# A change to a kernel

A Trainium2 kernel in Tile. Each change is traced through the code before it is run; then its result is given, and at the end why.

## The inputs

From the reference program:

~~~python
D_MODEL = 1024
BATCH = 1
SEQ = 512
DEPTH = 1
HEAD_DIM = 64
RWKV_HEADS = 8
ATTN_HEADS = 8
RWKV_WIDTH = RWKV_HEADS * HEAD_DIM
ATTN_WIDTH = ATTN_HEADS * HEAD_DIM
D_MIX = RWKV_WIDTH + ATTN_WIDTH
DECAY_RANK = 64
ICLR_RANK = 64
MOBA_BLOCK = 256
MOBA_TOPK = 3
Q_CHUNK = 32
RMS_EPS = 1e-6
GN_EPS = 64e-5
NEG = -1e30
N_RWKV_COLS = 3 * RWKV_WIDTH + DECAY_RANK + ICLR_RANK
N_ATTN_COLS = 3 * ATTN_WIDTH
D_IN_PROJ = N_RWKV_COLS + N_ATTN_COLS + D_MIX
RWKV_SPLITS = (RWKV_WIDTH, 2 * RWKV_WIDTH, 3 * RWKV_WIDTH, 3 * RWKV_WIDTH + DECAY_RANK)
kernel_name = "hymba_rwkv7_moba_alibi_sandwich"
_drawn_inputs = setup_inputs
def setup_inputs(seed: int = 0) -> dict:
    key = jax.random.key(seed)
    ks = jax.random.split(key, 16)
    L, D = DEPTH, D_MODEL
    nrm = jax.random.normal
    return {
        "x": nrm(ks[0], (BATCH, SEQ, D), jnp.float32),
        "g_pre": 1.0 + 0.05 * nrm(ks[1], (L, D), jnp.float32),
        "w_in": nrm(ks[2], (L, D, D_IN_PROJ), jnp.float32) * D ** -0.5,
        "tshift_mu": jax.random.uniform(ks[3], (L, N_RWKV_COLS), jnp.float32),
        "w0": jax.random.uniform(ks[4], (L, RWKV_WIDTH), jnp.float32, -6.0, 1.0),
        "w2": nrm(ks[5], (L, DECAY_RANK, RWKV_WIDTH), jnp.float32) * 0.5 * DECAY_RANK ** -0.5,
        "a0": 0.1 * nrm(ks[6], (L, RWKV_WIDTH), jnp.float32),
        "a2": nrm(ks[7], (L, ICLR_RANK, RWKV_WIDTH), jnp.float32) * 0.5 * ICLR_RANK ** -0.5,
        "k_k": 0.85 + 0.05 * nrm(ks[8], (L, RWKV_WIDTH), jnp.float32),
        "k_a": 1.0 + 0.05 * nrm(ks[9], (L, RWKV_WIDTH), jnp.float32),
        "r_k": 0.1 * nrm(ks[10], (L, RWKV_HEADS, HEAD_DIM), jnp.float32),
        "lnx_w": 1.0 + 0.05 * nrm(ks[11], (L, RWKV_WIDTH), jnp.float32),
        "lnx_b": 0.02 * nrm(ks[12], (L, RWKV_WIDTH), jnp.float32),
        "w_out": nrm(ks[13], (L, D_MIX, D), jnp.float32) * D_MIX ** -0.5,
        "g_post": 1.0 + 0.05 * nrm(ks[14], (L, D), jnp.float32),
    }
def setup_inputs(seed=0):
    import zlib
    import numpy as np
    out = dict(_drawn_inputs(seed))
    spreads = {}
    factors = {'w2': 3.408, 'lnx_b': 4.393}
    for name, (base, spread) in spreads.items():
        noise = np.random.default_rng([zlib.crc32(name.encode()), seed]).standard_normal(out[name].shape)
        drawn = base * np.exp(spread * noise) if base else spread * noise
        out[name] = __import__('jax').numpy.asarray(drawn.astype(out[name].dtype))
    for name, factor in factors.items():
        out[name] = (out[name] * factor).astype(out[name].dtype)
    return out
~~~

## The kernel

This version passes the check below. Lines that stand in the diff are not repeated here, as marked.

~~~python
import math
from contextlib import ExitStack
import concourse.bass as bass
import concourse.tile as tile
from concourse import mybir
from concourse.masks import make_identity
from concourse._compat import with_exitstack
F32 = mybir.dt.float32
F32R = mybir.dt.float32r
AF = mybir.ActivationFunctionType
ALU = mybir.AluOpType
AX = mybir.AxisListType
PSUM = bass.MemoryType.PSUM
DRAM = bass.MemoryType.DRAM
# ... lines 15 to 23 stand in the diff
GN_EPS = 64e-5
NEG = -1e30
HALF_DECAY = 0.5 * math.exp(-0.5)
MU, W0, A0, KK, KA, LNW, LNB, RK, GP = 0, 13, 17, 21, 25, 29, 33, 37, 41
NPRM = 49
@with_exitstack
def hybrid_layer(ctx, tc, x, g_pre, w_in, tshift_mu, w0, w2, a0, a2, k_k, k_a, r_k,
                 lnx_w, lnx_b, w_out, g_post, out):
    nc = tc.nc
# ... lines 33 to 70 stand in the diff
    bones = cst.tile([128, 128], F32, name="bones")
# ... lines 72 to 87 stand in the diff
    nc.vector.memset(eps[:, 0:1], RMS_EPS)
    nc.vector.memset(eps[:, 1:2], GN_EPS)
    dist = cst.tile([128, T], F32, name="dist")
    nc.gpsimd.iota(dist, pattern=[[1, T]], base=128 - T, channel_multiplier=-1,
                   allow_small_or_imprecise_dtypes=True)
# ... lines 93 to 99 stand in the diff
    nc.vector.tensor_scalar(omm, prm[:, MU:MU + 13], -1.0, 1.0, ALU.mult, ALU.add)
    hprm = cst.tile([128, 16], F32, name="hprm")
    nc.vector.tensor_scalar(hprm[:, 0:8], prm[:, W0:W0 + 8], 0.5, None, ALU.mult)
    nc.vector.tensor_scalar(hprm[:, 8:12], prm[:, KA:KA + 4], 0.5, None, ALU.mult)
# ... lines 104 to 140 stand in the diff
            for k in range(KT):
                nc.tensor.matmul(ps, w[:, k * 128:(k + 1) * 128], h[:, k, :], start=(n == 0), stop=(n == 23))
                n += 1
        return ps
    def shifted(c0, m, name):
        ps = proj(c0)
        t = t2(name)
# ... lines 148 to 160 stand in the diff
        thw = t2("thw")
        nc.scalar.activation(thw, ps, AF.Tanh, scale=0.5, bias=hprm[:, p:p + 1])
        ps = mps("ps_za")
        nc.tensor.matmul(ps, lora[64:128, 128 * p:128 * p + 128], wa[64:128, :], start=True, stop=True)
        tha = t2("tha")
# ... lines 166 to 390 stand in the diff
                nc.scalar.activation(PT[:, 0:n], ps[:, 0:n], AF.Copy)
            ps = mps("ps_o")
# ... lines 393 to 485 stand in the diff
def kernel(**inputs):
    import numpy as _np
    import concourse.bacc as _bacc
    import concourse.tile as _tile
    from concourse import mybir as _mybir
    from concourse.bass_utils import run_bass_kernel_spmd as _run
    nc = _bacc.Bacc("TRN2", target_bir_lowering=False, num_devices=1)
    arrays, args = {}, []
    for name in _INS:
        a = _np.ascontiguousarray(inputs[name])
        arrays[f"in_{name}_dram"] = a
        args.append(nc.dram_tensor(f"in_{name}_dram", a.shape, _mybir.dt.from_np(a.dtype), kind="ExternalInput").ap())
    for i, (shape, dtype) in enumerate(_OUTS):
        dt = _mybir.dt.from_np(_np.dtype(dtype))
        args.append(nc.dram_tensor(f"out_{i}_dram", shape, dt, kind="ExternalOutput").ap())
    with _tile.TileContext(nc) as tc:
        hybrid_layer(tc, *args)
    r = _run(nc, [arrays], core_ids=[0])
    got = tuple(r.results[0][f"out_{i}_dram"] for i in range(len(_OUTS)))
    return got[0]
~~~

## The check

Each version is built for the chip and then run in the instruction-level simulator with its race detector on. The run must end, and the outputs must be finite and agree with the reference within bounds. A version can fail by a data race, a semaphore race, a deadlock, NaN or inf, wrong values, a read of memory that it has not written, or a refusal by the build. The simulator fills memory that was never written with NaN and refuses most reads of bytes that still belong to an earlier tile. Tile gives a tile its slot at its first write; tiles of one tag take their slots in the order in which the code first writes them, while other ready work may be reordered; a deadlock over slots is found when the kernel is built. The race detector takes semaphore waits and drains, with what follows from them, as order. Queue order serves between TensorE's matmuls and transposes, except in the row-tile case below; on another engine it does not order a compute instruction's write after an earlier compute instruction's read, whatever the distance. It also counts as data races, when nothing orders them, two engines on one PSUM bank and 32-partition quadrant, reads included; two matmuls from different row tiles of one tiling mode into one bank and quadrant; and two Pool instructions in which different Q7 cores both read or both write the same 16 partitions, the cores being counted from each operand's start partition. A wait on an engine's compute instruction covers its earlier compute instructions. Most reads of SBUF or PSUM bytes last written under another tensor's name are refused, padding included.

## Change 1, to the kernel above

~~~diff
--- before.py
+++ after.py
@@ -15,9 +15,10 @@
 T = 512
 D = 1024
 HD = 64
-C = 32
+C = 64
 NCH = T // C
 NP = 4
+NH = 8
 KT = D // 128
 NB = T // 128
 RMS_EPS = 1e-6
@@ -33,38 +34,38 @@
     cst = ctx.enter_context(tc.tile_pool(name="cst", bufs=1))
     big = ctx.enter_context(tc.tile_pool(name="big", bufs=1))
     wp = ctx.enter_context(tc.tile_pool(name="wp", bufs=2))
-    tp = ctx.enter_context(tc.tile_pool(name="tp", bufs=12))
+    tp = ctx.enter_context(tc.tile_pool(name="tp", bufs=6))
     sm = ctx.enter_context(tc.tile_pool(name="sm", bufs=2))
-    dr = ctx.enter_context(tc.tile_pool(name="dr", bufs=2, space=DRAM))
+    dr = ctx.enter_context(tc.tile_pool(name="dr", bufs=1, space=DRAM))
     pp = ctx.enter_context(tc.tile_pool(name="pp", bufs=2, space=PSUM))
     pm = ctx.enter_context(tc.tile_pool(name="pm", bufs=3, space=PSUM))
     pc = ctx.enter_context(tc.tile_pool(name="pc", bufs=3, space=PSUM))
-    slots = {n: big.tile([128, 2048], F32, tag=n, name=n) for n in
-             ("AR0", "AR1", "Am0", "Am1", "BT0", "BT1", "BK", "UV", "V", "aq", "ak", "ya")}
+    names = ["Am0", "Am1", "Am2", "Am3", "AR0", "AR1", "BT0", "BT1", "UV0", "UV1", "BK", "BQ", "V", "qk"]
+    slots = {n: big.tile([128, 2048], F32, tag=n, name=n) for n in names}
     def slot(name, *dims):
         letters = "abcd"[:len(dims)]
         kw = dict(zip(letters, dims))
         return slots[name].rearrange(f"p ({' '.join(letters)}) -> p {' '.join(letters)}", **kw)
-    def t2(name, shape=(128, T), tag="t", bufs=7):
-        return tp.tile(list(shape), F32, tag=tag, name=name, bufs=bufs)
-    def mps(name, shape=(128, 512)):
-        return pm.tile(list(shape), F32, tag="m", name=name)
-    def cps(name, shape):
+    def reslot(name, *dims):
+        return big.tile([128, *dims], F32R, tag=name, name="r_" + name)
+    def t2(name, *dims):
+        return tp.tile([128, *(dims or (T,))], F32, tag="t", name=name)
+    def mps(name):
+        return pm.tile([128, 512], F32, tag="m", name=name)
+    def cps(name, *shape):
         return pc.tile(list(shape), F32, tag="c", name=name)
+    def small(name, *shape, bufs=2):
+        return sm.tile(list(shape), F32, name=name, tag=name, bufs=bufs)
     xt = x[0].rearrange("(b p) d -> p b d", p=128)
-    xsb = []
+    xsb = [slot(f"Am{b}", 2, D) for b in range(NB)]
     for b in range(NB):
-        xs = wp.tile([128, D], F32, tag="wraw", name="xs", bufs=2)
-        nc.sync.dma_start(xs, xt[:, b, :])
-        xsb.append(xs)
-    rows = cst.tile([NPRM, 128], F32, name="rows")
-    for src, at, n in ((tshift_mu, MU, 13), (w0, W0, 4), (a0, A0, 4), (k_k, KK, 4), (k_a, KA, 4),
-                       (lnx_w, LNW, 4), (lnx_b, LNB, 4), (g_pre, GP, 8)):
+        nc.sync.dma_start(xsb[b][:, 0, :], xt[:, b, :])
+    rows = t2("rows", 128)
+    for src, at, n in ((g_pre, GP, 8), (tshift_mu, MU, 13), (w0, W0, 4), (a0, A0, 4), (k_k, KK, 4),
+                       (k_a, KA, 4), (lnx_w, LNW, 4), (lnx_b, LNB, 4)):
         nc.sync.dma_start(rows[at:at + n, :], src[0].rearrange("(a p) -> a p", p=128))
     nc.sync.dma_start(rows[RK:RK + 4, :], r_k[0].rearrange("(a e) j -> a (e j)", e=2))
     lora = cst.tile([128, 512], F32, name="lora")
-    nc.sync.dma_start(lora[0:64, :], w2[0])
-    nc.sync.dma_start(lora[64:128, :], a2[0])
     win = w_in[0].rearrange("(k p) c -> p k c", p=128)
     ident = cst.tile([128, 128], F32, name="ident")
     make_identity(nc, ident)
@@ -72,16 +73,14 @@
     nc.vector.memset(bones, 0.0)
     nc.vector.memset(bones[0:64, 0:64], 1.0)
     nc.vector.memset(bones[64:128, 64:128], 1.0)
-    mask = cst.tile([128, 4, 32], F32, name="mask")
-    nc.vector.memset(mask, 0.0)
-    for g in range(4):
-        for half in range(2):
-            blk = mask[32 * g:32 * g + 32, 2 * half + (g % 2), :]
-            nc.vector.memset(blk, 1.0)
-            nc.gpsimd.affine_select(out=blk, in_=blk, pattern=[[1, 32]],
-                                    compare_op=ALU.is_gt if half == 0 else ALU.is_ge,
+    mask = cst.tile([128, 2, C], F32, name="mask")
+    nc.vector.memset(mask, 1.0)
+    for g in range(2):
+        for i, op in enumerate((ALU.is_gt, ALU.is_ge)):
+            blk = mask[64 * g:64 * g + 64, i, :]
+            nc.gpsimd.affine_select(out=blk, in_=blk, pattern=[[1, C]], compare_op=op,
                                     fill=0.0, base=0, channel_multiplier=-1)
-    keep = cst.tile([128, NCH, C], F32, name="keep")
+    keep = cst.tile([128, 2 * NCH, 32], F32, name="keep")
     nc.vector.memset(keep, 1.0)
     nc.vector.memset(keep[:, :, 0:1], 0.0)
     eps = cst.tile([128, 2], F32, name="eps")
@@ -93,7 +92,7 @@
     nc.gpsimd.affine_select(out=dist, in_=dist, pattern=[[-1, T]], compare_op=ALU.is_ge,
                             fill=256.0 * NEG, base=T - 128, channel_multiplier=1)
     ps = mps("ps_prm")
-    nc.tensor.transpose(ps[:, 0:NPRM], rows, ident[0:NPRM, 0:NPRM])
+    nc.tensor.transpose(ps[:, 0:NPRM], rows[0:NPRM, :], ident[0:NPRM, 0:NPRM])
     prm = cst.tile([128, NPRM], F32, name="prm")
     nc.vector.tensor_copy(prm, ps[:, 0:NPRM])
     omm = cst.tile([128, 13], F32, name="omm")
@@ -104,37 +103,28 @@
     nc.vector.tensor_scalar(hprm[:, 12:16], prm[:, KA:KA + 4], -0.5, 1.0, ALU.mult, ALU.add)
     def col(i):
         return prm[:, i:i + 1]
-    xhi = big.tile([128, KT, T], F32R, tag="xh", name="xhi", bufs=2)
-    xlo = big.tile([128, KT, T], F32R, tag="xh", name="xlo", bufs=2)
-    scaled = []
+    xhi = big.tile([128, KT, T], F32R, name="xhi")
+    xlo = big.tile([128, KT, T], F32R, name="xlo")
     for b in range(NB):
-        sq = slot(("AR0", "AR1")[b // 2], 2, D)[:, b % 2, :]
-        ss = sm.tile([128, 1], F32, name="ss", bufs=4)
-        nc.scalar.activation(sq, xsb[b], AF.Square, accum_out=ss)
-        rs = sm.tile([128, 1], F32, name="rs", bufs=4)
-        nc.scalar.activation(rs, ss, AF.Sqrt, scale=1.0 / D, bias=eps[:, 0:1])
-        rr = sm.tile([128, 1], F32, name="rr", bufs=4)
-        nc.vector.reciprocal(rr, rs)
-        xn = slot(("Am0", "Am1")[b // 2], 2, D)[:, b % 2, :]
-        nc.vector.tensor_scalar(xn, xsb[b], rr, None, ALU.mult)
-        scaled.append(xn)
+        ss = small("ss", 128, 1, bufs=4)
+        nc.scalar.activation(xsb[b][:, 1, :], xsb[b][:, 0, :], AF.Square, accum_out=ss)
+        nc.scalar.activation(ss, ss, AF.Sqrt, scale=1.0 / D, bias=eps[:, 0:1])
+        nc.vector.reciprocal(ss, ss)
+        nc.vector.tensor_scalar(xsb[b][:, 1, :], xsb[b][:, 0, :], ss, None, ALU.mult)
     for k in range(KT):
         ps = mps("ps_x")
         for b in range(NB):
-            nc.tensor.transpose(ps[:, b * 128:(b + 1) * 128], scaled[b][:, k * 128:(k + 1) * 128], ident)
+            nc.tensor.transpose(ps[:, b * 128:(b + 1) * 128], xsb[b][:, 1, k * 128:(k + 1) * 128], ident)
         nc.scalar.activation(xhi[:, k, :], ps, AF.Copy, scale=col(GP + k))
         nc.vector.scalar_tensor_tensor(xlo[:, k, :], ps, col(GP + k), xhi[:, k, :].bitcast(F32),
                                        ALU.mult, ALU.subtract)
-    def split_w(src):
-        raw = wp.tile([128, 1024], F32, tag="wraw", name="wraw", bufs=2)
-        nc.sync.dma_start(raw.rearrange("p (k c) -> p k c", k=src.shape[1]) if len(src.shape) == 3 else raw, src)
-        hi = wp.tile([128, 1024], F32R, tag="whi", name="whi", bufs=2)
-        lo = wp.tile([128, 1024], F32R, tag="wlo", name="wlo", bufs=2)
+    def proj(c0):
+        raw = wp.tile([128, 1024], F32, tag="wraw", name="wraw")
+        nc.sync.dma_start(raw.rearrange("p (k c) -> p k c", k=KT), win[:, :, c0:c0 + 128])
+        hi = wp.tile([128, 1024], F32R, tag="whi", name="whi")
+        lo = wp.tile([128, 1024], F32R, tag="wlo", name="wlo")
         nc.scalar.activation(hi, raw, AF.Copy)
         nc.gpsimd.tensor_sub(lo, raw, hi.bitcast(F32))
-        return hi, lo
-    def proj(c0):
-        hi, lo = split_w(win[:, :, c0:c0 + 128])
         ps = pp.tile([128, T], F32, tag="p", name="ps_proj")
         n = 0
         for w, h in ((hi, xhi), (hi, xlo), (lo, xhi)):
@@ -148,13 +138,16 @@
         nc.scalar.activation(t, ps, AF.Copy, scale=omm[:, m:m + 1])
         nc.vector.scalar_tensor_tensor(t[:, 1:T], ps[:, 0:T - 1], col(MU + m), t[:, 1:T], ALU.mult, ALU.add)
         return t
+    AR = [slot(f"AR{p // 2}", 2, NCH, 2, C)[:, p % 2] for p in range(NP)]
+    Am = [slot(f"Am{p}", 2, NCH, 2, C) for p in range(NP)]
+    BT = [slot(f"BT{p // 2}", 2, NCH, 128)[:, p % 2] for p in range(NP)]
+    UV = [slot(f"UV{c // 4}", 4, NH, HD)[:, c % 4] for c in range(NCH)]
+    dec = cst.tile([128, NP, NCH], F32, name="dec")
+    bonus = [cst.tile([128, T], F32, name=f"bonus{p}") for p in range(NP)]
     wa = cst.tile([128, T], F32, name="wa")
-    lo_t = shifted(1536, 12, "lora_t")
-    nc.scalar.activation(wa[0:64, :], lo_t[0:64, :], AF.Tanh)
-    nc.vector.tensor_copy(wa[64:128, :], lo_t[64:128, :])
-    bonus = [None] * NP
-    yfeat = [None] * NP
-    def rwkv_prep(p, UV, q):
+    def flat(m):
+        return m.rearrange("p a b -> p (a b)")
+    def rwkv_prep(p):
         k = shifted(512 + 128 * p, 4 + p, "k")
         ps = mps("ps_zw")
         nc.tensor.matmul(ps, lora[0:64, 128 * p:128 * p + 128], wa[0:64, :], start=True, stop=True)
@@ -166,225 +159,227 @@
         nc.scalar.activation(tha, ps, AF.Tanh, scale=0.5, bias=hprm[:, 4 + p:5 + p])
         nc.vector.tensor_scalar(thw, thw, -HALF_DECAY, -HALF_DECAY, ALU.mult, ALU.add)
         L = t2("L")
-        nc.vector.tensor_tensor_scan(L, keep.rearrange("p a b -> p (a b)"), thw, 0.0, ALU.mult, ALU.add)
-        E = sm.tile([128, NCH, C + 1], F32, name="E", bufs=1)
-        nc.gpsimd.memset(E[:, :, 0:1], 1.0)
-        Lv = L.rearrange("p (a b) -> p a b", b=C)
-        nc.scalar.activation(E[:, :, 1:C + 1], Lv, AF.Exp)
+        nc.vector.tensor_tensor_scan(L, flat(keep), thw, 0.0, ALU.mult, ALU.add)
+        L4 = L.rearrange("p (c h t) -> p c h t", h=2, t=32)
+        hl = small("hl", 128, NCH, 1)
+        nc.vector.tensor_copy(hl, L4[:, :, 0, 31:32])
+        nc.vector.tensor_tensor(L4[:, :, 0, :], L4[:, :, 0, :], hl.to_broadcast([128, NCH, 32]), ALU.subtract)
+        dl = small("dl", 128, NCH, 1)
+        nc.vector.tensor_add(dl[:, 0:NCH - 1], L4[:, 0:NCH - 1, 1, 31:32], hl[:, 1:NCH])
+        nc.scalar.activation(dec[:, p, 0:NCH - 1], dl[:, 0:NCH - 1, 0], AF.Exp)
+        E = small("E", 128, NCH, C + 1, bufs=1)
+        nc.scalar.activation(E[:, :, 0:1], hl, AF.Exp, scale=-1.0)
+        nc.scalar.activation(E[:, :, 1:C + 1], L.rearrange("p (c t) -> p c t", t=C), AF.Exp)
         en = t2("en")
         nc.scalar.activation(en, L, AF.Exp, scale=-1.0)
-        dec = sm.tile([128, NCH], F32, name="dec", bufs=4)
-        nc.vector.tensor_copy(dec.rearrange("p (a b) -> p a b", b=1), E[:, :, C:C + 1])
         sq = t2("ksq")
         nc.scalar.activation(sq, k, AF.Square, scale=col(KK + p))
         ps = mps("ps_ss")
         for b in range(NB):
             nc.tensor.matmul(ps[:, 2 * b:2 * b + 2], sq[:, 128 * b:128 * b + 128], bones[:, 0:128:64],
                              start=True, stop=True)
-        n2 = sm.tile([128, 2 * NB], F32, name="n2", bufs=2)
+        n2 = small("n2", 128, 2 * NB)
         nc.vector.tensor_scalar(n2, ps[:, 0:2 * NB], 1e-24, None, ALU.max)
-        n1 = sm.tile([128, 2 * NB], F32, name="n1", bufs=2)
-        nc.scalar.activation(n1, n2, AF.Sqrt)
-        rn = t2("rn", (128, 2 * NB, 64))
-        nc.vector.reciprocal(n2, n1)
-        nc.vector.tensor_copy(rn, n2.unsqueeze(2).to_broadcast([128, 2 * NB, 64]))
+        nc.scalar.activation(n2, n2, AF.Sqrt)
+        nc.vector.reciprocal(n2, n2)
+        rn = t2("rn", 2 * NB, HD)
+        nc.vector.tensor_copy(rn, n2.unsqueeze(2).to_broadcast([128, 2 * NB, HD]))
         ps = mps("ps_rn")
         for b in range(NB):
-            nc.tensor.transpose(ps[:, 128 * b:128 * b + 128],
-                                rn[:, 2 * b:2 * b + 2, :].rearrange("p a b -> p (a b)"), ident)
+            nc.tensor.transpose(ps[:, 128 * b:128 * b + 128], flat(rn[:, 2 * b:2 * b + 2, :]), ident)
         kkn = t2("kkn")
         nc.vector.scalar_tensor_tensor(kkn, k, col(KK + p), ps, ALU.mult, ALU.mult)
+        v3 = lambda t: t.rearrange("p (c t) -> p c t", t=C)
+        BK = slot("BK", 2, NCH, 2, C)[:, p % 2]
+        nc.vector.scalar_tensor_tensor(AR[p][:, :, 0, :], v3(kkn), -1.0, E[:, :, 0:C], ALU.mult, ALU.mult)
+        nc.vector.tensor_mul(kkn, kkn, en)
         g = t2("g")
         nc.vector.tensor_scalar(g, tha, hprm[:, 8 + p:9 + p], hprm[:, 12 + p:13 + p], ALU.mult, ALU.add)
-        kp = t2("kp")
-        nc.vector.tensor_mul(kp, k, g)
+        nc.vector.tensor_mul(k, k, g)
         nc.vector.tensor_scalar(tha, tha, 0.5, 0.5, ALU.mult, ALU.add)
-        kb = t2("kb")
-        nc.vector.tensor_mul(kb, kkn, en)
+        nc.vector.tensor_mul(BK[:, :, 0, :], v3(kkn), v3(tha))
+        nc.vector.tensor_mul(BK[:, :, 1, :], v3(k), v3(en))
         r = shifted(128 * p, p, "r")
-        AR = slot(f"AR{q}", NCH, 4, C)
-        BK = slot("BK", NCH, 4, C)
-        v4 = lambda t: t.rearrange("p (a b) -> p a b", b=C)
-        for e in range(2):
-            h = slice(64 * e, 64 * e + 64)
-            for M in (AR, BK):
-                nc.gpsimd.memset(M[h, :, 1 - e:4:2, :], 0.0)
-            nc.vector.tensor_mul(BK[h, :, e, :], v4(kb)[h], v4(tha)[h])
-            nc.vector.tensor_mul(BK[h, :, 2 + e, :], v4(kp)[h], v4(en)[h])
-            nc.vector.scalar_tensor_tensor(AR[h, :, e, :], v4(kkn)[h], -1.0, E[h, :, 0:C], ALU.mult, ALU.mult)
-            nc.vector.tensor_mul(AR[h, :, 2 + e, :], v4(r)[h], E[h, :, 1:C + 1])
-        rk = t2("rk")
-        nc.vector.scalar_tensor_tensor(rk, r, col(RK + p), kp, ALU.mult, ALU.mult)
-        Am = slot(f"Am{q}", NCH, 4, C)
-        BT = slot(f"BT{q}", NCH, 128)
-        for c0 in range(0, NCH, 4):
-            ps = mps("ps_A")
-            for c in range(4):
-                nc.tensor.matmul(ps[:, 128 * c:128 * c + 128], BK[:, c0 + c].rearrange("p a b -> p (a b)"),
-                                 AR[:, c0 + c].rearrange("p a b -> p (a b)"), start=True, stop=True)
-            nc.vector.tensor_mul(Am[:, c0:c0 + 4].rearrange("p c a b -> p c (a b)"),
-                                 ps.rearrange("p (c n) -> p c n", c=4),
-                                 mask.rearrange("p a b -> p (a b)").unsqueeze(1).to_broadcast([128, 4, 128]))
+        nc.vector.tensor_mul(AR[p][:, :, 1, :], v3(r), E[:, :, 1:C + 1])
+        nc.vector.scalar_tensor_tensor(r, r, col(RK + p), k, ALU.mult, ALU.mult)
+        msk = flat(mask).unsqueeze(1).to_broadcast([128, 4, 128])
+        for c0 in (0, 4):
+            for e in range(2):
+                h = slice(64 * e, 64 * e + 64)
+                ps = mps("ps_A")
+                for c in range(4):
+                    nc.tensor.matmul(ps[:, 128 * c:128 * c + 128], flat(BK[h, c0 + c]), flat(AR[p][h, c0 + c]),
+                                     start=True, stop=True)
+                nc.vector.tensor_mul(Am[p][:, e, c0:c0 + 4].rearrange("p c a b -> p c (a b)"),
+                                     ps.rearrange("p (c n) -> p c n", c=4), msk)
             ps = mps("ps_BT")
             for c in range(4):
-                nc.tensor.transpose(ps[:, 128 * c:128 * c + 128],
-                                    BK[:, c0 + c].rearrange("p a b -> p (a b)"), ident)
-            nc.scalar.activation(BT[:, c0:c0 + 4, :], ps.rearrange("p (c n) -> p c n", c=4), AF.Copy)
+                nc.tensor.transpose(ps[:, 128 * c:128 * c + 128], flat(BK[:, c0 + c]), ident)
+            nc.scalar.activation(BT[p][:, c0:c0 + 4, :], ps.rearrange("p (c n) -> p c n", c=4), AF.Copy)
+        for hf in range(2):
+            d = slice(32 * hf, 32 * hf + 32)
+            nc.sync.dma_start(bd[hf, p].rearrange("n s t -> s n t"),
+                              Am[p][d, :, :, 0, d].rearrange("s e c t -> s (e c) t"))
         v = shifted(1024 + 128 * p, 8 + p, "v")
         ps = mps("ps_bon")
-        nc.tensor.matmul(ps, bones, rk, start=True, stop=True)
-        bonus[p] = cst.tile([128, T], F32, name=f"bonus{p}")
+        nc.tensor.matmul(ps, bones, r, start=True, stop=True)
         nc.vector.tensor_mul(bonus[p], ps, v)
         ps = mps("ps_vt")
         for b in range(NB):
             nc.tensor.transpose(ps[:, 128 * b:128 * b + 128], v[:, 128 * b:128 * b + 128], ident)
         pv = ps.rearrange("p (b e i) -> p b e i", b=NB, e=2)
-        for s in range(4):
-            for e in range(2):
-                dst = UV[64 + 32 * e:96 + 32 * e, s:NCH:4, q, :]
-                src = pv[32 * s:32 * s + 32, :, e, :]
-                if e:
+        for g in range(2):
+            uv = slot(f"UV{g}", 4, NH, HD)
+            for s in range(2):
+                dst = uv[64:128, s:4:2, 2 * p:2 * p + 2, :]
+                src = pv[64 * s:64 * s + 64, 2 * g:2 * g + 2]
+                if s:
                     nc.vector.tensor_copy(dst, src)
                 else:
                     nc.scalar.activation(dst, src, AF.Copy)
-        return AR, Am, BT, dec
-    def rwkv_inverse(ops):
-        bd = dr.tile([2, 2, NCH, C, C], F32, name="bd", tag="bd")
-        qd = dr.tile([2, 2, NCH, C, C], F32, name="qd", tag="qd")
-        for q in range(2):
+    bd = dr.tile([2, NP, 2 * NCH, 32, 32], F32, name="bd")
+    qd = dr.tile([2, NP, 2 * NCH, 32, 32], F32, name="qd")
+    td = dr.tile([NP, 2 * NCH, 32, 32], F32, name="td")
+    def rwkv_inverse():
+        BQ = slot("BQ", 2, 32, 32)
+        B, Q = BQ[:, 0], BQ[:, 1]
+        nc.sync.dma_start(flat(B), bd.rearrange("h p n s t -> (h p n) (s t)"))
+        tm = sm.tile([128, 240], F32, name="tm", bufs=1)
+        nc.vector.tensor_copy(Q, B)
+        nc.vector.memset(flat(Q)[:, 0:1024:33], 1.0)
+        for u in range(1, 31):
+            w = 31 - u
+            t = tm[:, 0:u * w].rearrange("n (s t) -> n s t", t=w)
+            nc.vector.tensor_mul(t, Q[:, 0:u, u:u + 1].to_broadcast([128, u, w]),
+                                 B[:, u:u + 1, u + 1:32].to_broadcast([128, u, w]))
+            nc.vector.tensor_add(Q[:, 0:u, u + 1:32], Q[:, 0:u, u + 1:32], t)
+        nc.sync.dma_start(qd.rearrange("h p n s t -> (h p n) (s t)"), flat(Q))
+        nc.vector.tensor_copy(B[0:64], Q[0:64].rearrange("n s t -> n t s"))
+        nc.sync.dma_start(td.rearrange("p n s t -> (p n) (s t)"), flat(B[0:64]))
+        QX = slot("BK", 2 * NH * NCH // 2, 32)
+        nc.sync.dma_start(QX[0:32], td.rearrange("p n s t -> s (p n) t"))
+        for p in range(NP):
+            for hf in range(2):
+                d = slice(32 * hf, 32 * hf + 32)
+                nc.sync.dma_start(Am[p][d, :, :, 0, d].rearrange("s e c t -> s (e c) t"),
+                                  qd[hf, p].rearrange("n s t -> s n t"))
+        for p in range(NP):
+            ps = mps("ps_x1")
             for e in range(2):
-                nc.sync.dma_start(bd[q, e].rearrange("c s t -> s c t"), ops[q][1][32 * e:32 * e + 32, :, e, :])
-        BQ = slot("BK", 2, C, C)
-        B, Q = BQ[0:64, 0], BQ[0:64, 1]
-        nc.sync.dma_start(B.rearrange("n s t -> n (s t)"), bd.rearrange("q e c s t -> (q e c) (s t)"))
-        tm = sm.tile([64, 256], F32, name="tm", bufs=1)
-        nc.vector.tensor_copy(Q, B)
-        nc.vector.memset(Q.rearrange("n s t -> n (s t)")[:, 0:C * C:C + 1], 1.0)
-        for u in range(1, C - 1):
-            w = C - 1 - u
-            t = tm[:, 0:u * w].rearrange("n (s t) -> n s t", t=w)
-            nc.vector.tensor_mul(t, Q[:, 0:u, u:u + 1].to_broadcast([64, u, w]),
-                                 B[:, u:u + 1, u + 1:C].to_broadcast([64, u, w]))
-            nc.vector.tensor_add(Q[:, 0:u, u + 1:C], Q[:, 0:u, u + 1:C], t)
-        nc.sync.dma_start(qd.rearrange("q e c s t -> (q e c) (s t)"), Q.rearrange("n s t -> n (s t)"))
-        for q in range(2):
+                for c in range(NCH):
+                    n = e * NCH + c
+                    nc.tensor.matmul(ps[32:64, 32 * n:32 * n + 32], Am[p][0:32, e, c, 0, 32:64],
+                                     QX[0:32, 16 * p + n, :], start=True, stop=True)
+            nc.vector.tensor_copy(QX[32:64, 16 * p:16 * p + 16, :],
+                                  ps[32:64].rearrange("s (n t) -> s n t", t=32))
+            ps = mps("ps_x2")
             for e in range(2):
-                nc.sync.dma_start(ops[q][1][32 * e:32 * e + 32, :, e, :], qd[q, e].rearrange("c s t -> s c t"))
-    def rwkv_chain(ops, UV, yt):
-        P = None
-        f = lambda m: m.rearrange("p a b -> p (a b)")
-        yp = None
+                for c in range(NCH):
+                    n = e * NCH + c
+                    nc.tensor.matmul(ps[0:32, 32 * n:32 * n + 32], QX[32:64, 16 * p + n, :],
+                                     Am[p][32:64, e, c, 0, 32:64], start=True, stop=True)
+            nc.scalar.activation(Am[p][0:32, :, :, 0, 32:64].rearrange("s e c t -> s (e c) t"),
+                                 ps[0:32].rearrange("s (n t) -> s n t", t=32), AF.Copy)
+    yt = slot("BK", NB, NH, HD)
+    def rwkv_chain():
+        P = [None, None]
         for c in range(NCH):
-            rp = cps("rp", [64, 2, HD])
-            for q in range(2):
-                AR, Am, BT, dec = ops[q]
-                nc.tensor.matmul(rp[:, q, :], f(Am[64:128, c, 0:2, :]), UV[64:128, c, q, :], start=True, stop=(P is None))
-                if P is not None:
-                    nc.tensor.matmul(rp[:, q, :], f(AR[:, c, 0:2, :]), P[:, q, :], start=False, stop=True)
-            rs = sm.tile([64, 2, HD], F32, name="rsb", bufs=2)
-            nc.scalar.activation(rs, rp, AF.Copy)
-            up = cps("up", [64, 2, HD])
-            for q in range(2):
-                nc.tensor.matmul(up[:, q, :], f(ops[q][1][0:64, c, 0:2, :]), rs[:, q, :], start=True, stop=True)
-            nc.vector.tensor_copy(UV[0:64, c, :, :], up)
-            if c < NCH - 1:
-                dp = cps("dp", [128, 2, HD])
-                Pn = sm.tile([128, 2, HD], F32, name="Pst", bufs=3)
-                for q in range(2):
-                    AR, Am, BT, dec = ops[q]
-                    nc.tensor.matmul(dp[:, q, :], BT[:, c, :], UV[:, c, q, :], start=True, stop=True)
-                    if P is None:
-                        nc.vector.tensor_scalar(Pn[:, q, :], dp[:, q, :], dec[:, c:c + 1], None, ALU.mult)
+            uv = UV[c]
+            for g in range(2):
+                hs = slice(4 * g, 4 * g + 4)
+                heads = [(h, 4 * g + h, 2 * g + h // 2, h % 2) for h in range(4)]
+                P0 = P[g]
+                rp = cps("rp", 64, 4, HD)
+                for i, h, p, e in heads:
+                    nc.tensor.matmul(rp[:, i, :], Am[p][64:128, e, c, 0, :], uv[64:128, h, :],
+                                     start=True, stop=(c == 0))
+                    if c:
+                        j = slice(64 * e, 64 * e + 64)
+                        nc.tensor.matmul(rp[:, i, :], AR[p][j, c, 0, :], P0[j, i // 2, :], start=False, stop=True)
+                rs = small("rsb", 64, 4, HD, bufs=2)
+                nc.scalar.activation(rs, rp, AF.Copy)
+                up = cps("up", 64, 4, HD)
+                for i, h, p, e in heads:
+                    nc.tensor.matmul(up[:, i, :], Am[p][0:64, e, c, 0, :], rs[:, i, :], start=True, stop=True)
+                nc.vector.tensor_copy(uv[0:64, hs, :], up)
+                if c < NCH - 1:
+                    dp = cps("dp", 128, 2, HD)
+                    for i, h, p, e in heads:
+                        nc.tensor.matmul(dp[64 * e:64 * e + 64, i // 2, :], BT[p][:, c, 64 * e:64 * e + 64],
+                                         uv[:, h, :], start=True, stop=True)
+                    Pn = small(f"P{g}", 128, 2, HD, bufs=2)
+                    db = dec[:, 2 * g:2 * g + 2, c:c + 1].to_broadcast([128, 2, HD])
+                    if c:
+                        nc.vector.tensor_add(Pn, dp, P0)
+                        nc.vector.tensor_mul(Pn, Pn, db)
                     else:
-                        Pd = sm.tile([128, HD], F32, name="Pd", bufs=2)
-                        nc.gpsimd.tensor_scalar(Pd, P[:, q, :], dec[:, c:c + 1], None, ALU.mult)
-                        nc.vector.scalar_tensor_tensor(Pn[:, q, :], dp[:, q, :], dec[:, c:c + 1], Pd,
-                                                       ALU.mult, ALU.add)
-            yp = cps("yp", [64, 2, HD])
-            o = 64 * (c % 2)
-            for q in range(2):
-                AR, Am, BT, dec = ops[q]
-                nc.tensor.matmul(yp[:, q, :], f(Am[:, c, 2:4, :]), UV[:, c, q, :], start=True, stop=(P is None))
-                if P is not None:
-                    nc.tensor.matmul(yp[:, q, :], f(AR[:, c, 2:4, :]), P[:, q, :], start=False, stop=True)
-            nc.scalar.activation(yt[o:o + 64, c // 2], yp, AF.Copy)
-            P = Pn
-            yield
-    def rwkv_norm(half, yt):
-        G = NB * 2
-        for c0 in range(0, NCH // 2, 4):
-            y = yt[:, c0:c0 + 4].rearrange("p c q i -> p (c q) i")
-            s1 = sm.tile([128, G], F32, name="s1", bufs=2)
-            nc.vector.tensor_reduce(s1, y, AX.X, ALU.add)
-            nc.vector.tensor_scalar(s1, s1, 1.0 / HD, None, ALU.mult)
-            nc.vector.tensor_sub(y, y, s1.unsqueeze(2).to_broadcast([128, G, HD]))
-            sq = t2("gsq", (128, G, HD), tag="n", bufs=1)
-            nc.scalar.activation(sq, y, AF.Square)
-            s2 = sm.tile([128, G], F32, name="s2", bufs=2)
-            nc.vector.tensor_reduce(s2, sq, AX.X, ALU.add)
-            nc.scalar.activation(s2, s2, AF.Sqrt, scale=1.0 / HD, bias=eps[:, 1:2])
-            nc.vector.reciprocal(s2, s2)
-            nc.vector.tensor_mul(y, y, s2.unsqueeze(2).to_broadcast([128, G, HD]))
-            ps = mps("ps_y")
-            for c in range(4):
-                nc.tensor.transpose(ps[:, 128 * c:128 * c + 128],
-                                    yt[:, c0 + c].rearrange("p q i -> p (q i)"), ident)
-            pv = ps.rearrange("p (c e t) -> p c e t", e=2, t=C)
-            for q in range(2):
-                p = 2 * half + q
-                yn = t2("yn", tag="n", bufs=1)
-                cs = slice(64 * c0, 64 * c0 + 256)
-                for e in range(2):
-                    h = slice(64 * e, 64 * e + 64)
-                    nc.scalar.activation(yn[h, cs].rearrange("p (c t) -> p c t", t=C),
-                                         pv[64 * q:64 * q + 64, :, e, :], AF.Identity,
-                                         scale=prm[h, LNW + p:LNW + p + 1], bias=prm[h, LNB + p:LNB + p + 1])
-                nc.vector.tensor_add(bonus[p][:, cs], yn[:, cs], bonus[p][:, cs])
-                yfeat[p] = bonus[p]
-    aq, ak = [None] * NP, [None] * NP
-    yfa = [None] * NP
-    def attn_v():
-        V = slot("V", NB, 512)
-        for p in range(NP):
-            ps = proj(2688 + 128 * p)
-            t = t2("va")
-            nc.scalar.activation(t, ps, AF.Copy)
-            ps = mps("ps_va")
-            for b in range(NB):
-                nc.tensor.transpose(ps[:, 128 * b:128 * b + 128], t[:, 128 * b:128 * b + 128], ident)
-            nc.vector.tensor_copy(V[:, :, 128 * p:128 * p + 128], ps.rearrange("p (b n) -> p b n", b=NB))
-            yield
-        yield V
+                        nc.vector.tensor_mul(Pn, dp, db)
+                    P[g] = Pn
+                yp = cps("yp", 64, 4, HD)
+                for i, h, p, e in heads:
+                    nc.tensor.matmul(yp[:, i, :], Am[p][:, e, c, 1, :], uv[:, h, :], start=True, stop=(c == 0))
+                    if c:
+                        j = slice(64 * e, 64 * e + 64)
+                        nc.tensor.matmul(yp[:, i, :], AR[p][j, c, 1, :], P0[j, i // 2, :], start=False, stop=True)
+                nc.scalar.activation(yt[64 * (c % 2):64 * (c % 2) + 64, c // 2, hs, :], yp, AF.Copy)
+            if c % 2:
+                rwkv_norm(c // 2)
+    def rwkv_norm(b):
+        y = yt[:, b]
+        s1 = small("s1", 128, NH)
+        nc.vector.tensor_reduce(s1, y, AX.X, ALU.add)
+        nc.vector.tensor_scalar(s1, s1, 1.0 / HD, None, ALU.mult)
+        nc.vector.tensor_sub(y, y, s1.unsqueeze(2).to_broadcast([128, NH, HD]))
+        sq = t2("gsq", NH, HD)
+        nc.scalar.activation(sq, y, AF.Square)
+        s2 = small("s2", 128, NH)
+        nc.vector.tensor_reduce(s2, sq, AX.X, ALU.add)
+        nc.scalar.activation(s2, s2, AF.Sqrt, scale=1.0 / HD, bias=eps[:, 1:2])
+        nc.vector.reciprocal(s2, s2)
+        nc.vector.tensor_mul(y, y, s2.unsqueeze(2).to_broadcast([128, NH, HD]))
+    def rwkv_out(p):
+        ps = mps("ps_y")
+        for b in range(NB):
+            nc.tensor.transpose(ps[:, 128 * b:128 * b + 128], flat(yt[:, b, 2 * p:2 * p + 2, :]), ident)
+        yn = t2("yn")
+        nc.scalar.activation(yn, ps, AF.Identity, scale=col(LNW + p), bias=col(LNB + p))
+        nc.vector.tensor_add(bonus[p], yn, bonus[p])
+    V = slot("V", NB, 512)
+    qk = slot("qk", 2, 2, T)
+    ya = slot("BQ", NB, 512)
+    def attn_v(p):
+        ps = proj(2688 + 128 * p)
+        t = t2("va")
+        nc.scalar.activation(t, ps, AF.Copy)
+        ps = mps("ps_va")
+        for b in range(NB):
+            nc.tensor.transpose(ps[:, 128 * b:128 * b + 128], t[:, 128 * b:128 * b + 128], ident)
+        nc.vector.tensor_copy(V[:, :, 128 * p:128 * p + 128], ps.rearrange("p (b n) -> p b n", b=NB))
     def attn_qk(p):
         ps = proj(1664 + 128 * p)
-        aq[p] = qkb[0][:, p, :]
-        nc.scalar.activation(aq[p], ps, AF.Copy, scale=0.125)
-        yield
+        nc.scalar.activation(qk[:, p % 2, 0, :], ps, AF.Copy, scale=0.125)
         ps = proj(2176 + 128 * p)
-        ak[p] = qkb[1][:, p, :]
-        nc.vector.tensor_copy(ak[p], ps)
-        yield
-    def attn_head(h, V, ya):
+        nc.vector.tensor_copy(qk[:, p % 2, 1, :], ps)
+    def attn_head(h):
         p, e = h // 2, h % 2
         rg = slice(64 * e, 64 * e + 64)
-        bias = sm.tile([128, T], F32, name="bias", bufs=1)
+        q, k = qk[rg, p % 2, 0, :], qk[rg, p % 2, 1, :]
+        bias = t2("bias")
         nc.vector.tensor_scalar(bias, dist, 2.0 ** -(h + 1), None, ALU.mult)
         for b in range(NB):
             n = (b + 1) * 128
             ps = mps("ps_s")
-            nc.tensor.matmul(ps[:, 0:n], aq[p][rg, 128 * b:128 * b + 128], ak[p][rg, 0:n], start=True, stop=True)
-            S = t2("S", tag="s", bufs=4)
-            m = sm.tile([128, 1], F32, name="mx", bufs=4)
-            nc.vector.tensor_tensor_reduce(S[:, 0:n], ps[:, 0:n], bias[:, T - n:T], 1.0, -3.0e38,
-                                           ALU.add, ALU.max, m)
-            nc.vector.tensor_scalar(m, m, -1.0, None, ALU.mult)
-            su = sm.tile([128, 1], F32, name="su", bufs=4)
-            nc.scalar.activation(S[:, 0:n], S[:, 0:n], AF.Exp, bias=m, accum_out=su)
-            nc.vector.reciprocal(su, su)
+            nc.tensor.matmul(ps[:, 0:n], q[:, 128 * b:128 * b + 128], k[:, 0:n], start=True, stop=True)
+            S = t2("S")
+            m = small("mx", 128, 2, bufs=4)
+            nc.vector.tensor_tensor_reduce(S[:, 0:n], ps[:, 0:n], bias[:, T - n:T], -1.0, 3.0e38,
+                                           ALU.add, ALU.min, m[:, 0:1])
+            nc.scalar.activation(S[:, 0:n], S[:, 0:n], AF.Exp, scale=-1.0, bias=m[:, 0:1], accum_out=m[:, 1:2])
+            nc.vector.reciprocal(m[:, 1:2], m[:, 1:2])
             ps = mps("ps_pt")
             for j in range(b + 1):
                 nc.tensor.transpose(ps[:, 128 * j:128 * j + 128], S[:, 128 * j:128 * j + 128], ident)
-            PT = t2("PT", tag="s", bufs=4)
+            PT = t2("PT")
             if b % 2:
                 nc.vector.tensor_copy(PT[:, 0:n], ps[:, 0:n])
             else:
@@ -393,93 +388,92 @@
             for j in range(b + 1):
                 nc.tensor.matmul(ps[:, 0:HD], PT[:, 128 * j:128 * j + 128], V[:, j, 64 * h:64 * h + 64],
                                  start=(j == 0), stop=(j == b))
-            nc.vector.tensor_scalar(ya[:, b, 64 * h:64 * h + 64], ps[:, 0:HD], su, None, ALU.mult)
-            yield
-    gate = [None] * (2 * NP)
+            nc.vector.tensor_scalar(ya[:, b, 64 * h:64 * h + 64], ps[:, 0:HD], m[:, 1:2], None, ALU.mult)
+    def gate(i):
+        return slot(f"AR{i // 4}", 4, T)[:, i % 4]
     def gates(i):
         ps = proj(3200 + 128 * i)
         t = t2("gt")
         nc.scalar.activation(t, ps, AF.Tanh, scale=0.5)
-        gate[i] = gt[i // 4][:, i % 4, :]
-        nc.vector.scalar_tensor_tensor(gate[i], t, 1.0, ps, ALU.add, ALU.mult)
-    def run(gen):
-        for _ in gen:
-            pass
-    def half_prep(half):
-        UV = slot("UV", NCH, 2, HD)
-        ops = [rwkv_prep(2 * half + q, UV, q) for q in range(2)]
-        rwkv_inverse(ops)
-        return ops, UV
-    def half_chain(half, ops, UV, fill):
-        yt = wp.tile([128, NCH // 2, 2, HD], F32, tag="yt", name="yt", bufs=1)
-        for c, _ in enumerate(rwkv_chain(ops, UV, yt)):
-            for f in fill.get(c, []):
-                f()
-        rwkv_norm(half, yt)
-    h0 = half_prep(0)
-    gv = attn_v()
-    for _ in range(NP):
-        next(gv)
-    V = next(gv)
-    qkb = [slot("aq", NP, T), slot("ak", NP, T)]
-    for p in range(NP):
-        run(attn_qk(p))
-    half_chain(0, *h0, {})
-    h1 = half_prep(1)
-    gt = [slot("BK", 4, T), slot("aq", 4, T)]
-    ya = slot("ya", NB, 512)
-    for h in range(2 * NP):
-        run(attn_head(h, V, ya))
-    for i in range(2 * NP):
-        gates(i)
-    half_chain(1, *h1, {})
-    yhi = big.tile([128, KT, T], F32R, tag="xh", name="yhi", bufs=2)
-    ylo = big.tile([128, KT, T], F32R, tag="xh", name="ylo", bufs=2)
+        nc.vector.scalar_tensor_tensor(gate(i), t, 1.0, ps, ALU.add, ALU.mult)
+    yhi, ylo = [None] * 2, [None] * 2
     def gated(i, src):
         y = t2("yg")
-        nc.vector.scalar_tensor_tensor(y, src, 0.5, gate[i], ALU.mult, ALU.mult)
-        nc.scalar.activation(yhi[:, i, :], y, AF.Copy)
-        nc.gpsimd.tensor_sub(ylo[:, i, :], y, yhi[:, i, :].bitcast(F32))
-    for p in range(NP):
-        ps = mps("ps_ya")
-        for b in range(NB):
-            nc.tensor.transpose(ps[:, 128 * b:128 * b + 128], ya[:, b, 128 * p:128 * p + 128], ident)
-        gated(NP + p, ps)
-    for p in range(NP):
-        gated(p, yfeat[p])
-    who = [big.tile([128, 2, 1024], F32R, tag=n, name="who") for n in ("AR0", "AR1", "V", "BT0")]
-    wlo = [big.tile([128, 2, 1024], F32R, tag=n, name="wlo") for n in ("Am0", "Am1", "ak", "BT1")]
-    for k in range(KT):
-        raw = wp.tile([128, 1024], F32, tag="wraw", name="wor", bufs=2)
+        nc.vector.scalar_tensor_tensor(y, src, 0.5, gate(i), ALU.mult, ALU.mult)
+        nc.scalar.activation(yhi[i // 4][:, i % 4, :], y, AF.Copy)
+        nc.vector.tensor_sub(ylo[i // 4][:, i % 4, :], y, yhi[i // 4][:, i % 4, :].bitcast(F32))
+    who, wlo = [None] * 4, [None] * 4
+    def wout(k):
+        raw = wp.tile([128, 1024], F32, tag="wraw", name="wor")
         nc.sync.dma_start(raw, w_out[0, 128 * k:128 * k + 128, :])
+        if who[k // 2] is None:
+            who[k // 2] = reslot(f"Am{k // 2}", 2, 1024)
+            wlo[k // 2] = reslot(("BT0", "BT1", "UV0", "UV1")[k // 2], 2, 1024)
         hi, lo = who[k // 2][:, k % 2, :], wlo[k // 2][:, k % 2, :]
         nc.scalar.activation(hi, raw, AF.Copy)
         nc.gpsimd.tensor_sub(lo, raw, hi.bitcast(F32))
-    gpb = wp.tile([128, D], F32, tag="yt", name="gpb", bufs=1)
+    nc.sync.dma_start(lora[0:64, :], w2[0])
+    nc.sync.dma_start(lora[64:128, :], a2[0])
+    lt = shifted(1536, 12, "lora_t")
+    nc.scalar.activation(wa[0:64, :], lt[0:64, :], AF.Tanh)
+    nc.vector.tensor_copy(wa[64:128, :], lt[64:128, :])
+    for p in range(NP):
+        rwkv_prep(p)
+    rwkv_inverse()
+    for p in range(NP):
+        attn_v(p)
+    for p in range(2):
+        attn_qk(p)
+    rwkv_chain()
+    for h in range(4):
+        attn_head(h)
+    for p in range(2, NP):
+        attn_qk(p)
+    for p in range(NP):
+        rwkv_out(p)
+    for h in range(4, NH):
+        attn_head(h)
+    order = [4, 5, 6, 7, 0, 1, 2, 3]
+    for i in order:
+        gates(i)
+        wout(i)
+    gpb = wp.tile([128, D], F32, tag="gpb", name="gpb", bufs=1)
     nc.sync.dma_start(gpb, g_post.to_broadcast([128, D]))
-    order = [4, 5, 6, 7, 0, 1, 2, 3]
+    yhi[1], ylo[1] = reslot("V", 4, T), reslot("qk", 4, T)
+    for p in range(NP):
+        ps = mps("ps_ya")
+        for b in range(NB):
+            nc.tensor.transpose(ps[:, 128 * b:128 * b + 128], ya[:, b, 128 * p:128 * p + 128], ident)
+        gated(NP + p, ps)
+    yhi[0], ylo[0] = reslot("BK", 4, T), reslot("BQ", 4, T)
+    for p in range(NP):
+        gated(p, bonus[p])
     for b in range(NB):
-        xs = wp.tile([128, D], F32, tag="whi", name="xres", bufs=2)
+        xs = wp.tile([128, D], F32, tag="whi", name="xres")
         nc.sync.dma_start(xs, xt[:, b, :])
-        o = wp.tile([128, 2, 512], F32, tag="wlo", name="o", bufs=2)
-        st = sm.tile([128, 3], F32, name="st", bufs=2)
+        o = wp.tile([128, 2, 512], F32, tag="wlo", name="o")
+        st = small("st", 128, 3)
         for n in range(2):
-            ps = pp.tile([128, 512], F32, tag="p", name="ps_out")
+            if n:
+                ps = mps("ps_out")
+            else:
+                ps = pp.tile([128, 512], F32, tag="p", name="ps_out")
             i = 0
-            for y, ws in ((yhi, who), (ylo, who), (yhi, wlo)):
-                for k in order:
-                    nc.tensor.matmul(ps, y[:, k, 128 * b:128 * b + 128],
-                                     ws[k // 2][:, k % 2, 512 * n:512 * n + 512], start=(i == 0), stop=(i == 23))
-                    i += 1
+            for g in (1, 0):
+                for y, ws in ((yhi, who), (ylo, who), (yhi, wlo)):
+                    for k in range(4 * g, 4 * g + 4):
+                        nc.tensor.matmul(ps, y[g][:, k % 4, 128 * b:128 * b + 128],
+                                         ws[k // 2][:, k % 2, 512 * n:512 * n + 512],
+                                         start=(i == 0), stop=(i == 23))
+                        i += 1
             sq = t2("osq")
             nc.scalar.activation(sq, ps, AF.Square, accum_out=st[:, n:n + 1])
             nc.vector.tensor_mul(o[:, n, :], ps, gpb[:, 512 * n:512 * n + 512])
         nc.vector.tensor_add(st[:, 2:3], st[:, 0:1], st[:, 1:2])
         nc.scalar.activation(st[:, 2:3], st[:, 2:3], AF.Sqrt, scale=1.0 / D, bias=eps[:, 0:1])
         nc.vector.reciprocal(st[:, 2:3], st[:, 2:3])
-        nc.vector.scalar_tensor_tensor(o.rearrange("p a b -> p (a b)"), o.rearrange("p a b -> p (a b)"),
-                                       st[:, 2:3], xs, ALU.mult, ALU.add)
-        nc.sync.dma_start(out[0, 128 * b:128 * b + 128, :], o.rearrange("p a b -> p (a b)"))
+        nc.vector.scalar_tensor_tensor(flat(o), flat(o), st[:, 2:3], xs, ALU.mult, ALU.add)
+        nc.sync.dma_start(out[0, 128 * b:128 * b + 128, :], flat(o))
 _INS = ['x', 'g_pre', 'w_in', 'tshift_mu', 'w0', 'w2', 'a0', 'a2', 'k_k', 'k_a', 'r_k', 'lnx_w', 'lnx_b',
         'w_out', 'g_post']
 _OUTS = [((1, 512, 1024), 'float32')]
~~~

### Trace

1. Hunks in order.
- Constants: C goes from 32 to 64, so NCH = 8; NH = 8 is new.
- Pools: tp has 6 bufs under one tag "t"; there are 14 big slots of [128,2048] fp32. x is loaded into slots Am0..3, `rows` becomes a "t" tile, and the lora DMAs move later.
- mask becomes [128,2,64], selected on 64-partition blocks; keep becomes [128,16,32].
- The prm transpose reads `rows[0:NPRM]`.
- xhi and xlo get their own tags; rmsnorm runs in place in the Am slots; split_w is folded into proj.
- Views AR, Am, BT and UV are new, with dec and bonus in cst.
- rwkv_prep uses per-head K=64 matmuls and DMAs the diagonal blocks to bd. rwkv_inverse works on 32-blocks plus ps_x1 and ps_x2. rwkv_chain uses rp, up, dp and yp (pc, tag "c", 3 bufs). Attention uses a min-reduce.
- The tail adds reslot tiles and a new call order, and ps_out alternates between pp and pm.

2. SBUF per partition, in KiB.
- big: 14×8 + 2×16 = 144.
- wp: wraw, whi and wlo are 8 each, gpb is 4, giving 28.
- tp: 6×2 = 12.
- cst: lora 2, ident 0.5, bones 0.5, mask 0.5, keep 2, dist 2, wa 2, bonus 8, small tiles about 0.6, giving about 18.1.
- sm: E 2080 B, tm 960 B, rsb 2048 B, P0 and P1 2048 B, small tiles under 1.5 KiB, giving about 8.5.
- The total is about 210.6 KiB.

3. The Trainium skill, "SBUF — State Buffer", gives about 208 KiB usable, so the sum is needed in bytes.
- big 147456, wp 28672, tp 12288.
- cst: 2048+512+512+512+2048+32+2048+224+64+64+128+8192+2048 = 18432.
- sm: ss 128, hl 64, dl 64, E 2080, n2 64, tm 960, rsb 2048, P 2048, s1 64, s2 64, mx 128, st 64 = 7776.
- The total is 214624 B, against about 212,800 B (about 208 KiB), which is about 1,800 B over.

4. The same sum for the passing version tests whether that limit binds.
- big: 12×8192 + 32768 = 131072.
- wp: 24576 + yt 4096 = 28672.
- tp: t 7×2048 + n 2048 + s 8192 = 24576.
- cst is about 19000 (rows 512 included) and sm about 7500.
- The total is about 210800 B, under about 208 KiB.

The old code therefore does not show any room above 208 KiB. The figure on that page is approximate, and the 224 KiB active size (229376 B) would hold the new version. A refusal for space is a live suspicion with a margin of about 1,800 B.

5. Can tag "t" deadlock with 6 slots? In rwkv_prep the first writes run k, thw, tha, L, en, ksq, so six tiles are live.
- thw is freed after the scan.
- L is freed after `en`.
- `rn` takes one of those two slots and kkn takes the other.
- ksq is freed by ps_ss, so g fits. rn is freed by ps_rn, so r fits.
- In attn_head, bias plus S and PT need three slots.

No cycle forms.

6. PSUM shapes: pp 2 + pm 3 + pc 3 = 8 banks. rp is [64,4,64] fp32, 1 KiB, padded to one bank. Within a (c, g) trip, rp is freed by the copy into `rs` before yp needs a fourth slot. `ps_x1` writes `ps[32:64, 32n:32n+32]` for n = 0..15, ending at column 512. Both its inputs start at partition 0, so it uses a single row tile. ps_x2 takes both inputs from partitions 32:64, also a single row tile.

7. ps_A: `ps = mps("ps_A")` sits inside `for e`, so the matmuls from `BK[0:64]` and from `BK[64:128]` land in different tiles and hence different banks. That line closes the row-tile question here.

8. rp in rwkv_chain. At c = 0 there are four matmuls with `Am[p][64:128, e, c, 0, :]` and `uv[64:128, h, :]`, all from row tile 64, with K = 64 and M = 64, into partitions 0:64 of one bank. At c = 1, g = 0:
- i = 0, e = 0: the first matmul reads rows 64:128 into `rp[:, 0, :]`. The second, `AR[p][j, c, 0, :], P0[j, i // 2, :]` with `j = slice(0, 64)`, reads rows 0:64 into the same `rp[:, 0, :]`.
- Both are 64×64 tiles, one tiling mode, and they use different row tiles while writing the same bank and quadrants 0 and 1.
- i = 1, e = 1: both matmuls use rows 64:128. The first follows a row-0 matmul into the same bank.
- i = 2 repeats the i = 0 pattern, and so does every trip up to c = 7.

9. Does anything order these matmuls? Both are TensorE instructions writing one tile, and they have queue order only, which the check does not accept across row tiles. The second matmul waits on P0 from VectorE. P0 derives from dp at c−1, which precedes the first rp matmul on TensorE, so that wait does not cover it. The Trainium skill, "PSUM — Partial Sum Buffer", states that different row tiles may not access one bank at the same time and that software must synchronise them. The old code paired a K=64 matmul with the K=128 `AR[:, c, 0:2, :]`, which is a different tiling mode. The new per-head split puts both matmuls in one mode. The conflict arises on every schedule from c = 1.

10. Other chain matmuls.
- up uses rows 0:64 throughout.
- dp has K = 128 with column tiles 0 and 64, in disjoint quadrants. For e = 0 the columns i//2 = 0, 1 are single start/stop matmuls, so cleared bits do no harm.
- yp at c ≥ 1 mixes K=128 matmuls with K=64 ones from rows 0 (i = 0, 2) and rows 64 (i = 1, 3), all into partitions 0:64 of one bank. This is a second instance of the conflict, separated only by a K=128 matmul in the queue.

11. Written before read.
- `rows[0:49]` is covered by the DMAs, with RK at 37:41.
- `dec[..., 0:7]` is read only for c < 7.
- uv[64:128] is written for chunks s, s+2 per g, and uv[0:64] is written from up before dp reads it.
- QX[32:64] is written before ps_x2.
- yt overwrites BK under the same tile name.
- tm needs at most u·w = 15·16 = 240, which equals its size.
- Each reslot tile is first written after the last readers of its predecessor: ya is transposed before ylo[0] is written, and yt is read by rwkv_out before yhi[0] is written.

12. Attention: S = −(s + bias), m = min(S), and exp(−S + m) = exp(s + bias − max), consistent with the old form if the scale applies after the add. The lines of rwkv_prep between 148 and 160 that the diff omits are left out and are not relied on.

13. Ranking. The space excess in step 3 would be met first, at build, but it rests on an approximate limit and a margin of about 1,800 B, so it is possible rather than certain. If the build succeeds, the row-tile conflict on rp in steps 8 and 9 occurs on every schedule at c = 1. The forecast is a data race in PSUM, with a refusal for space as the main alternative.

Verdict before the run: it fails with a data race (chance of passing: 6 in 100).

### Result

The version was refused by the build.

~~~text
ValueError: Not enough space for pool "sm" with 7.59375 kb per partition, max_allocated=0 in MemoryType.SB. There was 5.84375 kb per partition left
  Pool allocated at kernel.py:38
  line 496, in kernel: hybrid_layer(tc, *args)
~~~

## Trying a fix

Steps 2 and 3 found it: `sm` needs 7776 B, the message's 7.59375 kb, with 5.84375 kb left, so 1792 B are missing. `gpb`'s own 4 KiB tag can go into a dead slot. Steps 8 to 10 found the hidden row-tile conflict; `rp` and `yp` need full-K state matmuls.

~~~diff
--- before.py
+++ after.py
@@ -295,6 +295,5 @@
                                      start=True, stop=(c == 0))
                     if c:
-                        j = slice(64 * e, 64 * e + 64)
-                        nc.tensor.matmul(rp[:, i, :], AR[p][j, c, 0, :], P0[j, i // 2, :], start=False, stop=True)
+                        nc.tensor.matmul(rp[:, i, :], AR[p][:, c, 0, :], P0[:, i, :], start=False, stop=True)
                 rs = small("rsb", 64, 4, HD, bufs=2)
                 nc.scalar.activation(rs, rp, AF.Copy)
@@ -308,11 +307,15 @@
                         nc.tensor.matmul(dp[64 * e:64 * e + 64, i // 2, :], BT[p][:, c, 64 * e:64 * e + 64],
                                          uv[:, h, :], start=True, stop=True)
-                    Pn = small(f"P{g}", 128, 2, HD, bufs=2)
-                    db = dec[:, 2 * g:2 * g + 2, c:c + 1].to_broadcast([128, 2, HD])
-                    if c:
-                        nc.vector.tensor_add(Pn, dp, P0)
-                        nc.vector.tensor_mul(Pn, Pn, db)
-                    else:
-                        nc.vector.tensor_mul(Pn, dp, db)
+                    Pn = small(f"P{g}", 128, 4, HD, bufs=2)
+                    nc.vector.memset(Pn, 0.0)
+                    for e in range(2):
+                        j = slice(64 * e, 64 * e + 64)
+                        Pe = Pn[j, e:4:2, :]
+                        db = dec[j, 2 * g:2 * g + 2, c:c + 1].to_broadcast([64, 2, HD])
+                        if c:
+                            nc.vector.tensor_add(Pe, dp[j], P0[j, e:4:2, :])
+                            nc.vector.tensor_mul(Pe, Pe, db)
+                        else:
+                            nc.vector.tensor_mul(Pe, dp[j], db)
                     P[g] = Pn
                 yp = cps("yp", 64, 4, HD)
@@ -320,6 +323,5 @@
                     nc.tensor.matmul(yp[:, i, :], Am[p][:, e, c, 1, :], uv[:, h, :], start=True, stop=(c == 0))
                     if c:
-                        j = slice(64 * e, 64 * e + 64)
-                        nc.tensor.matmul(yp[:, i, :], AR[p][j, c, 1, :], P0[j, i // 2, :], start=False, stop=True)
+                        nc.tensor.matmul(yp[:, i, :], AR[p][:, c, 1, :], P0[:, i, :], start=False, stop=True)
                 nc.scalar.activation(yt[64 * (c % 2):64 * (c % 2) + 64, c // 2, hs, :], yp, AF.Copy)
             if c % 2:
@@ -438,6 +440,4 @@
         gates(i)
         wout(i)
-    gpb = wp.tile([128, D], F32, tag="gpb", name="gpb", bufs=1)
-    nc.sync.dma_start(gpb, g_post.to_broadcast([128, D]))
     yhi[1], ylo[1] = reslot("V", 4, T), reslot("qk", 4, T)
     for p in range(NP):
@@ -449,4 +449,6 @@
     for p in range(NP):
         gated(p, bonus[p])
+    gpb = big.tile([128, D], F32, tag="AR1", name="gpb")
+    nc.sync.dma_start(gpb, g_post.to_broadcast([128, D]))
     for b in range(NB):
         xs = wp.tile([128, D], F32, tag="whi", name="xres")
~~~

Moving `gpb` into `AR1` after the last gate read frees 4096 B. The state tiles grow by 2048 B, so `sm` needs 9824 B against 10080 B: 256 B remain. Zeros in the other head's rows leave each product unchanged, and `rp` keeps a single 64-row tile while `yp` has none. The risks are the new min-reduce in attention, the many slot reuses and a deadlock that the early refusal hid. Chance of passing: 66 in 100.

The patched version passed the check.

The patched version passes, so its space total fits and its new state matmuls give values within bounds; it was not run on a chip. The patch cures the space fault for the check. No run tried the `rp` and `yp` hunks alone, so the conflict is unproven; "need full-K" is too strong, since separate PSUM tiles per row tile would also do. The patch gives up the early `gpb` load and K=64 state matmuls.

## Why change 1 failed

All SBUF pools open at the same time must fit one per-partition budget together, by the build's message; the Trainium skill, "SBUF — State Buffer", puts it at about 208 KiB after the descriptor scratch. Before the change 12 slots stood in `slots`, and `gpb` shared tag "yt" with `yt`. The change moves `yt` into slot BK and leaves `gpb` its own 4096 B, so wp stays at 28672 B. Two more slots cost 16384 B, while tp, cst and sm together give back 14368 B, so the total rises by 2016 B to 214624 B.

On a chip. The build refuses this version, so no program exists and nothing reaches a chip.

The trace in hindsight. Step 3 had the cause. Step 2's rougher figures were about 1 KiB too high: "sm" is 7.6 KiB, not about 8.5, and the total is 209.6 KiB, not about 210.6. Step 4 softened the finding with "the 224 KiB active size (229376 B) would hold the new version", although the cited page subtracts the 16 KiB scratch.

Step 4's "sm about 7500" is false. The removed lines sum to 9472 B, including `bias` at 2048 B. The old total is 212608 B, not 210800 B, only about 200 B under the limit of about 212,800 B, which suggested that the limit binds.

Step 13 then called the excess "possible rather than certain" and ranked a run-time race above a build check that comes first.

Step 12 is wrong that the diff omits lines between 148 and 160: the hunk `@@ -148,13 +138,16 @@` prints all of them.

The row-tile conflict of steps 8 to 10 was never run. The patched version does not have it: its state matmuls use all 128 partitions, as in `AR[p][:, c, 0, :], P0[:, i, :]`.

To carry over. When a change adds or enlarges SBUF tiles, or alters their tags or `bufs`, sum all pools open at the same time in bytes for both versions. If the new total exceeds about 208 KiB per partition, rank the refusal for space ahead of any run-time fault.
